# A change to a kernel

A Trainium2 kernel in Tile for eight cores. Each change is traced through the code before it is run; then its result is given, and at the end why.

## The inputs

From the reference program:

~~~python
D_MODEL = 1024
BATCH = 1
SEQ = 2048
DEPTH = 1
N_META = 16
N_HEADS = 16
HEAD_DIM = 64
D_ATTN = N_HEADS * HEAD_DIM
D_CONV = D_MODEL
CONV_K = 31
Q_BLOCK = 128
LN_EPS = 1e-5
DEEPNORM_ALPHA = (2.0 * DEPTH) ** 0.25
DEEPNORM_BETA = (8.0 * DEPTH) ** -0.25
SPLITS = (D_ATTN, D_ATTN, D_ATTN,
          D_ATTN,
          D_CONV, D_CONV,
          D_CONV,
          D_MODEL, D_MODEL)
D_IN = sum(SPLITS)
kernel_name = "stickbreak_conformer_gated_hybrid"
_first_inputs = setup_float32
_narrow_inputs = setup_float32
~~~

The reference program's inputs, by name, type and shape, before any split over the cores:

~~~text
x: bfloat16 [1, 2048, 1024]
meta_tokens: bfloat16 [16, 1024]
emb_ln_g: bfloat16 [1024]
emb_ln_b: bfloat16 [1024]
w_in: bfloat16 [1, 1024, 9216]
dw_w: bfloat16 [1, 31, 1024]
dw_b: bfloat16 [1, 1024]
conv_ln_g: bfloat16 [1, 1024]
conv_ln_b: bfloat16 [1, 1024]
w_attn_out: bfloat16 [1, 1024, 1024]
w_conv_out: bfloat16 [1, 1024, 1024]
w_out: bfloat16 [1, 1024, 1024]
post_ln_g: bfloat16 [1, 1024]
post_ln_b: bfloat16 [1, 1024]
~~~

## The kernel

This version passes the check below.

~~~python
import concourse.bass as bass
from concourse import mybir
AF = mybir.ActivationFunctionType
ALU = mybir.AluOpType
BF = mybir.dt.bfloat16
F32 = mybir.dt.float32
ET = mybir.EngineType
GROUPS = [list(range(8))]
ALPHA = 2.0 ** 0.25
AHI = 1.1875
EPS = 1e-5
SW = 512
def input_shard_spec():
    c8 = ("core_a", "core_b", "hbm")
    return {"dw_w": (None, None, c8), "dw_b": (None, c8)}
def segments(t):
    nb = t + 1
    if t == 15:
        return [(12, 4, False), (8, 4, False), (4, 4, False), (1, 3, False), (0, 1, True)]
    ns = (128 * nb + 16 + 511) // 512
    out, hi = [], nb
    for i in range(ns):
        n = (hi + ns - i - 1) // (ns - i)
        out.append((hi - n, n, i == ns - 1))
        hi -= n
    return out
def kernel(tc, ins, outs):
    nc = tc.nc
    x, out = ins["x"], outs[0]
    w_in = ins["w_in"]
    pid = nc.sync.partition_id()
    with (
        tc.tile_pool(name="const", bufs=1) as cp,
        tc.tile_pool(name="big", bufs=1) as bp,
        tc.tile_pool(name="wk", bufs=2) as wk,
        tc.tile_pool(name="zp", bufs=2, space=bass.MemoryType.PSUM) as zp,
        tc.tile_pool(name="ap", bufs=1, space=bass.MemoryType.PSUM) as app,
        tc.tile_pool(name="fp", bufs=2, space=bass.MemoryType.PSUM) as fp,
        tc.manual_schedule(engines={ET.PE, ET.DVE, ET.Activation, ET.Pool, ET.SP}),
    ):
        xt = wk.tile([128, 2, 1024], BF, name="xt", tag="f4k", bufs=2)
        def load_x(c):
            nc.sync.dma_start(
                out=xt[64 * (c % 2):64 * (c % 2) + 64, c // 2, :],
                in_=x[0, bass.ds(pid * 64 + 512 * c, 64), :])
        load_x(0)
        load_x(1)
        prow = cp.tile([64, 128], BF, name="prow")
        nc.sync.dma_start(out=prow[0:8, :], in_=ins["emb_ln_g"][:].rearrange("(r p) -> r p", p=128))
        nc.sync.dma_start(out=prow[8:16, :], in_=ins["emb_ln_b"][:].rearrange("(r p) -> r p", p=128))
        load_x(2)
        load_x(3)
        mt = wk.tile([16, 1024], BF, name="mt", tag="b2k", bufs=4)
        nc.sync.dma_start(out=mt[:], in_=ins["meta_tokens"][:, :])
        wv = w_in[0].rearrange("(k p) n -> p k n", p=128)
        wp = [bp.tile([128, 8, 128], BF, name="wp%d" % s) for s in range(6)]
        def load_wp(s):
            nc.sync.dma_start(out=wp[s][:], in_=wv[:, :, bass.ds(pid * 128 + 1024 * s, 128)])
        for s in (1, 0, 2):
            load_wp(s)
        ident = cp.tile([128, 128], BF, name="ident")
        nc.gpsimd.memset(ident[:], 0.0)
        nc.gpsimd.affine_select(out=ident[:], in_=ident[:], pattern=[[-1, 128]], compare_op=ALU.not_equal, fill=1.0, base=0, channel_multiplier=1)
        nhalf = cp.tile([128, 1], F32, name="nhalf")
        nc.gpsimd.memset(nhalf[:], -0.5)
        ones_s = [cp.tile([128, 2, SW + 1], F32, name="s%d" % i) for i in range(3)]
        for t in ones_s:
            nc.gpsimd.memset(t[:, :, SW:SW + 1], 1.0)
        selA = cp.tile([128, 2, 128], BF, name="selA")
        mneg = cp.tile([128, 2, 128], BF, name="mneg")
        nc.gpsimd.memset(selA[:], 0.0)
        nc.gpsimd.memset(mneg[:], 0.0)
        for g in range(2):
            for h in range(2):
                v = selA[64 * h:64 * h + 64, g, :]
                nc.gpsimd.affine_select(out=v, in_=v, pattern=[[-1, 128]], compare_op=ALU.not_equal, fill=1.0, base=64 * g, channel_multiplier=1)
        for g in range(2):
            for h in range(2):
                v = mneg[64 * h:64 * h + 64, g, :]
                nc.gpsimd.affine_select(out=v, in_=v, pattern=[[-1, 128]], compare_op=ALU.is_gt, fill=-1.0e9, base=64 * g, channel_multiplier=1)
        i32 = cp.tile([128, 32], BF, name="i32")
        nc.gpsimd.memset(i32[:], 0.0)
        for sh in range(4):
            nc.gpsimd.affine_select(out=i32[:], in_=i32[:], pattern=[[-1, 32]], compare_op=ALU.not_equal, fill=1.0, base=-32 * sh, channel_multiplier=1)
        zer = cp.tile([128, SW + 1], F32, name="zer")
        nc.vector.memset(zer[:], 0.0)
        oinv = cp.tile([128, 128], BF, name="oinv")
        nc.vector.memset(oinv[:], 1.0 / 1024.0)
        ones = cp.tile([128, 128], BF, name="ones")
        nc.vector.memset(ones[:], 1.0)
        wsel = cp.tile([128, 4, 8], BF, name="wsel")
        nc.vector.memset(wsel[:], 0.0)
        vS = bp.tile([128, 17, 128], BF, name="vS")
        nc.vector.memset(vS[:, 16, :], 0.0)
        ihl = cp.tile([128, 2, 128], BF, name="ihl")
        nc.vector.tensor_scalar(ihl[:, 0, :], ident[:], AHI, None, ALU.mult)
        nc.vector.tensor_scalar(ihl[:, 1, :], ident[:], ALPHA - AHI, None, ALU.mult)
        pd = cp.tile([128, 2, 128], F32, name="pd")
        idf = wk.tile([128, 128], F32, name="idf")
        nc.vector.tensor_scalar(idf[:], ident[:], 0.5, None, ALU.mult)
        for e, sgn in ((0, 1.0), (1, -1.0)):
            nc.vector.tensor_scalar(pd[:, e, 0:64], idf[:, 64:128], sgn, None, ALU.mult)
            nc.vector.tensor_scalar(pd[:, e, 64:128], idf[:, 0:64], sgn, None, ALU.mult)
            nc.vector.tensor_tensor(pd[:, e, :], pd[:, e, :], idf[:], ALU.add)
        def veps(var_ap, p):
            ve = wk.tile([128, 1], F32, name="ve", bufs=3)
            nc.vector.tensor_scalar(ve[:p], var_ap, EPS, None, ALU.add)
            return ve
        def rpow(ve, p):
            rs = wk.tile([128, 1], F32, name="rs", bufs=3)
            nc.gpsimd.tensor_tensor(rs[:p], ve[:p], nhalf[:p], ALU.pow)
            return rs
        def rstd(var_ap, p):
            return rpow(veps(var_ap, p), p)
        ptp = fp.tile([128, 16], BF, name="ptp", tag="f")
        nc.tensor.transpose(ptp[:], prow[0:16, :], ident[0:16, 0:16])
        egb = cp.tile([128, 16], F32, name="egb")
        nc.scalar.activation(egb[:], ptp[:], AF.Copy)
        hTl = bp.tile([128, 4, 8, 64], BF, name="hTl")
        hmT = bp.tile([128, 8, 16], BF, name="hmT")
        hg = [bp.tile([128, 8, 512], BF, name="hg%d" % c, tag="k8", bufs=6) for c in range(4)]
        src = [xt[:, 0, :], xt[:, 1, :], mt[:]]
        rows = [128, 128, 16]
        mvs, ves, rss, tps = [None] * 3, [None] * 3, [None] * 3, [None] * 3
        def ln_bn(i):
            p = rows[i]
            st = wk.tile([128, 2, 6], F32, name="st", bufs=3)
            nc.vector.bn_stats(st[:p, 0, :], src[i][:, 0:512])
            nc.vector.bn_stats(st[:p, 1, :], src[i][:, 512:1024])
            mvs[i] = wk.tile([128, 2], F32, name="mv", bufs=3)
            nc.vector.bn_aggr(mvs[i][:p], st[:p])
            ves[i] = veps(mvs[i][:p, 1:2], p)
            rss[i] = rpow(ves[i], p)
        def ln_x(i):
            p = rows[i]
            xn = wk.tile([128, 1024], BF, name="xn", tag="b2k", bufs=4)
            nc.vector.tensor_scalar(xn[:p], src[i], mvs[i][:p, 0:1], rss[i][:p, 0:1], ALU.subtract, ALU.mult)
            ps = tps[i] = zp.tile([128, 2, 4, 256], BF, name="z")
            for k in range(8):
                nc.tensor.transpose(ps[:, k % 2, k // 2, :p], xn[:p, 128 * k:128 * k + 128], ident[:p, :p])
        def ln_out(i):
            p = rows[i]
            for k in range(8):
                v = tps[i][:, k % 2, k // 2, :p]
                if i < 2:
                    v, dst = v.rearrange("p (a i) -> p a i", a=2), hTl[:, 2 * i:2 * i + 2, k, :]
                else:
                    dst = hmT[:, k, :]
                if k % 2 == 0:
                    nc.vector.tensor_scalar(dst, v, egb[:, k:k + 1], egb[:, 8 + k:9 + k], ALU.mult, ALU.add)
                else:
                    nc.scalar.activation(dst, v, AF.Identity, scale=egb[:, k:k + 1], bias=egb[:, 8 + k:9 + k])
        ln_bn(0)
        ln_bn(1)
        ln_x(0)
        ln_out(0)
        ln_x(1)
        ln_bn(2)
        with tc.collective(replica_groups=GROUPS, shared_outs=[t[:] for t in hg], sems=4, stream="hg") as cc:
            incs = []
            for hf in range(2):
                if hf == 1:
                    ln_out(1)
                    ln_x(2)
                    ln_out(2)
                for c in (2 * hf, 2 * hf + 1):
                    incs.append(cc.remote_dma_broadcast_einops(
                        hg[c][:], hTl[:, c, :, :].rearrange("p k i -> p (k i)"),
                        remote_sem=cc.sems[c], repeat="R p f -> S p R f"))
            for c in range(4):
                cc.wait_inc(cc.sems[c], incs[c], acquire=[hg[c][:]])
        for si in (3, 5, 4):
            nc.vector.tensor_copy(wp[si][:, 0, 0:1], hTl[:, 2, 6, 0:1])
            load_wp(si)
        nc.sync.dma_start(out=prow[32:40, :], in_=ins["conv_ln_g"][0].rearrange("(r p) -> r p", p=128))
        nc.sync.dma_start(out=prow[40:48, :], in_=ins["conv_ln_b"][0].rearrange("(r p) -> r p", p=128))
        nc.sync.dma_start(out=prow[48:49, :], in_=ins["dw_b"][:, :])
        for sh in range(4):
            b0 = 1 if sh == 3 else 0
            r0 = 2 - sh + 4 * b0
            for g in range(4):
                nc.sync.dma_start(
                    out=wsel[32 * sh:32 * sh + 32, g, b0:8],
                    in_=ins["dw_w"][0, r0:31:4, 32 * g:32 * g + 32].rearrange("b c -> c b"),
                    allow_slow_non_contiguous=True)
        pgb = []
        for nm in ("post_ln_g", "post_ln_b"):
            t = cp.tile([128, 512], BF, name=nm + "_t")
            for n in range(2):
                nc.sync.dma_start(out=t[64 * n:64 * n + 64, :], in_=ins[nm][0, 512 * n:512 * n + 512].partition_broadcast(64))
            pgb.append(t)
        cgb = cp.tile([128, 17], F32, name="cgb")
        wd = cp.tile([128, 4, 8, 32], BF, name="wd")
        def conv_consts():
            ptc = fp.tile([128, 17], BF, name="ptc", tag="f")
            nc.tensor.transpose(ptc[:], prow[32:49, :], ident[32:49, 32:49])
            nc.scalar.activation(cgb[:], ptc[:], AF.Copy)
            for g in range(4):
                nc.vector.tensor_tensor(
                    wd[:, g], i32[:].unsqueeze(1).to_broadcast([128, 8, 32]),
                    wsel[:, g, :].unsqueeze(2).to_broadcast([128, 8, 32]), ALU.mult)
        wts = {}
        def wload(name, src):
            ts = []
            for i in range(2):
                t = bp.tile([128, 8, 512], BF, name=name, tag="k8", bufs=6)
                nc.sync.dma_start(out=t[:], in_=src[:, :, 512 * i:512 * i + 512])
                ts.append(t)
            wts[name] = lambda k, c0, n: ts[c0 // 512][:, k, c0 % 512:c0 % 512 + n]
        W0 = {"zc": 6144, "ga": 7168, "gc": 8192}
        def load_w0(name):
            wload(name, wv[:, :, W0[name]:W0[name] + 1024])
        def load_sq(name, key):
            wload(name, ins[key][0].rearrange("(k p) n -> p k n", p=128))
        kT = bp.tile([128, 16 + 2048], BF, name="kT")
        qT, szas, uTs, u4s = {}, {}, {}, {}
        def hv(c):
            return hg[c][:].rearrange("p r (k i) -> p r k i", k=8)
        def proj(ps, s, rhs):
            for k in range(8):
                nc.tensor.matmul(ps, lhsT=wp[s][:, k, :], rhs=rhs(k), start=(k == 0), stop=(k == 7))
        rhm = lambda k: hmT[:, k, :]
        def w1_k(c):
            v = hv(c)
            p = fp.tile([128, 512], F32, name="pk", tag="f")
            proj(p[:], 1, lambda k: v[:, :, k, :])
            nc.scalar.activation(kT[:, 16 + 512 * c:528 + 512 * c], p[:], AF.Copy)
            if c == 0:
                p = fp.tile([128, 16], F32, name="pkm", tag="f")
                proj(p[:], 1, rhm)
                nc.scalar.activation(kT[:, 0:16], p[:], AF.Copy)
        def w1_q(c):
            v = hv(c)
            p = fp.tile([128, 512], F32, name="pq", tag="f")
            proj(p[:], 0, lambda k: v[:, :, k, :])
            q = bp.tile([128, 512], BF, name="qT", bufs=3)
            nc.scalar.activation(q[:], p[:], AF.Copy)
            qT[c] = q
        def w1_v(c):
            v = hv(c)
            p = fp.tile([128, 4, 128], F32, name="pv", tag="f")
            for i in range(4):
                for k in range(8):
                    for e in range(2):
                        nc.tensor.matmul(p[64 * e:64 * e + 64, i, :], lhsT=v[:, 2 * i + e, k, :], rhs=wp[2][:, k, :],
                                         start=(k == 0), stop=(k == 7), tile_position=(0, 64 * e), skip_group_check=True)
            nc.scalar.activation(vS[:, 4 * c:4 * c + 4, :], p[:], AF.Copy)
            if c == 0:
                p = fp.tile([16, 128], F32, name="pvm", tag="f")
                for k in range(8):
                    nc.tensor.matmul(p[:], lhsT=hmT[:, k, :], rhs=wp[2][:, k, :], start=(k == 0), stop=(k == 7))
                nc.scalar.activation(vS[0:16, 16, :], p[:], AF.Copy)
        def w1_z(c):
            v = hv(c)
            p = fp.tile([128, 512], F32, name="pz", tag="f")
            proj(p[:], 3, lambda k: v[:, :, k, :])
            sg = wk.tile([128, 512], BF, name="sg", tag="b1k", bufs=6)
            nc.scalar.activation(sg[:], p[:], AF.Sigmoid)
            za = wk.tile([128, 512], BF, name="za", tag="b1k", bufs=6)
            nc.scalar.activation(za[:], p[:], AF.Copy)
            sza = bp.tile([128, 512], BF, name="sza", bufs=4)
            nc.vector.tensor_tensor(sza[:], za[:], sg[:], ALU.mult)
            szas[c] = sza
        def w1_g(c):
            v = hv(c)
            p = fp.tile([128, 512], F32, name="pg", tag="f")
            proj(p[:], 5, lambda k: v[:, :, k, :])
            sg = wk.tile([128, 512], BF, name="sgg", tag="b1k", bufs=6)
            nc.scalar.activation(sg[:], p[:], AF.Sigmoid)
            return sg
        def w1_u(c, sg):
            v = hv(c)
            p = fp.tile([128, 512], F32, name="pu", tag="f")
            proj(p[:], 4, lambda k: v[:, :, k, :])
            ur = wk.tile([128, 512], BF, name="ur", tag="b1k", bufs=6)
            nc.scalar.activation(ur[:], p[:], AF.Copy)
            uT = bp.tile([128, 544], BF, name="uT", bufs=2)
            uTs[c] = uT
            if c == 0:
                pm = fp.tile([128, 2, 16], F32, name="pum", tag="f")
                proj(pm[:, 0, :], 5, rhm)
                proj(pm[:, 1, :], 4, rhm)
                sgm = wk.tile([128, 16], BF, name="sgm")
                nc.scalar.activation(sgm[:], pm[:, 0, :], AF.Sigmoid)
                nc.vector.memset(uT[:, 0:16], 0.0)
                nc.vector.tensor_tensor(uT[:, 16:32], pm[:, 1, :], sgm[:], ALU.mult)
            else:
                nc.vector.tensor_copy(uT[:, 0:32], uTs[c - 1][:, 512:544])
            nc.vector.tensor_tensor(uT[:, 32:544], ur[:], sg[:], ALU.mult)
            u4 = bp.tile([128, 4, 540], BF, name="u4", bufs=2)
            u4s[c] = u4
            for s in range(4):
                for g in range(4):
                    nc.sync.dma_start(out=u4[32 * s:32 * s + 32, g, :], in_=uT[32 * g:32 * g + 32, 4 - s:544 - s])
        later = []
        def a2a(dst, src):
            with tc.collective(replica_groups=GROUPS, shared_outs=[dst], sems=1, stream="a2a") as cc:
                inc = cc.remote_dma_broadcast_einops(dst, src, remote_sem=cc.sems[0], rearrange="R p S f -> S p R f")
                cc.wait_inc(cc.sems[0], inc, acquire=[dst])
        crecv = [bp.tile([128, 2, 8, 64], BF, name="crecv%d" % i) for i in range(2)]
        def conv(c):
            ps = fp.tile([128, 512], F32, name="pc", tag="f")
            for b in range(8):
                for g in range(4):
                    nc.tensor.matmul(ps[32 * g:32 * g + 32, :], lhsT=wd[:, g, b, :], rhs=u4s[c][:, g, 4 * b:4 * b + 512],
                                     start=(b == 0), stop=(b == 7), tile_position=(0, 32 * g))
            cs = wk.tile([128, 8, 64], BF, name="csend", tag="b1k", bufs=6)
            nc.scalar.activation(cs[:].rearrange("p r i -> p (r i)"), ps[:], AF.Identity, bias=cgb[:, 16:17])
            later.append(lambda: a2a(crecv[c // 2][:, c % 2, :, :], cs[:]))
        orecv = [bp.tile([128, 8, 64], BF, name="orecv%d" % c) for c in range(4)]
        cnt = [0]
        chunk_o, chunk_os = {}, {}
        class Unit:
            def __init__(self, t, si, nsegs, b0, nb, meta, prev):
                self.t, self.c, self.si, self.last = t, t // 4, si, si == nsegs - 1
                self.n = 128 * nb + (16 if meta else 0)
                self.k0 = 0 if meta else 16 + 128 * b0
                self.slots = ([(0, 16)] if meta else []) + [((16 if meta else 0) + 128 * i, b0 + i) for i in range(nb)]
                self.prev = prev
                self.ql = slice(128 * (t % 4), 128 * (t % 4) + 128)
            def scores(self):
                n, diag = self.n, self.si == 0
                z = self.z = zp.tile([128, 2, 512], F32, name="z")
                for h in range(2):
                    nc.tensor.matmul(z[:, h, 0:n], lhsT=qT[self.c][64 * h:64 * h + 64, self.ql], rhs=kT[64 * h:64 * h + 64, self.k0:self.k0 + n],
                                     start=True, stop=not diag)
                if diag:
                    for g in range(2):
                        for h in range(2):
                            nc.tensor.matmul(z[:, h, n - 128:n], lhsT=selA[64 * h:64 * h + 64, g, :], rhs=mneg[64 * h:64 * h + 64, g, :],
                                             start=False, stop=(g == 1))
                self.s = ones_s[cnt[0] % 3]
                cnt[0] += 1
                nc.scalar.activation(self.s[:, :, SW - n:SW], z[:, :, 0:n], AF.Sigmoid, scale=-0.125)
            def sticks(self):
                n, lo = self.n, SW - self.n
                e = self.e = bp.tile([128, 2, SW + 1], F32, name="E", bufs=4)
                for h in range(2):
                    src, dst = self.s[:, h, lo:SW + 1], e[:, h, lo:SW + 1]
                    rsrc = bass.AP(src.tensor, src.offset + n, [list(src.ap[0]), [-1, n + 1]])
                    rdst = bass.AP(dst.tensor, dst.offset + n, [list(dst.ap[0]), [-1, n + 1]])
                    init = 1.0 if self.prev is None else self.prev.e[:, h, SW - self.prev.n:SW - self.prev.n + 1]
                    nc.vector.tensor_tensor_scan(rdst, rsrc, zer[:, 0:n + 1], init, ALU.mult, ALU.add)
                a = self.a = wk.tile([128, 2, 512], BF, name="a", bufs=4)
                nc.gpsimd.tensor_tensor(a[:, :, 0:n], e[:, :, lo + 1:SW + 1], e[:, :, lo:SW], ALU.subtract)
            def turn(self):
                ptr = app.tile([128, 4, 2, 128], BF, name="ptr")
                for sl, (off, blk) in enumerate(self.slots):
                    for h in range(2):
                        nc.tensor.transpose(ptr[:, sl, h, :], self.a[:, h, off:off + 128], ident[:])
                m = len(self.slots)
                self.aT = wk.tile([128, 4, 2, 128], BF, name="aT", bufs=3)
                nc.scalar.activation(self.aT[:, 0:m], ptr[:, 0:m], AF.Copy)
            def values(self):
                c, tt = self.c, self.t % 4
                if tt == 0 and self.si == 0:
                    chunk_o[c] = app.tile([128, 4, 128], F32, name="o")
                    chunk_os[c] = wk.tile([128, 8, 64], BF, name="osend", bufs=2)
                o = chunk_o[c][:, tt, :]
                m = len(self.slots)
                for sl, (off, blk) in enumerate(self.slots):
                    for h in range(2):
                        nc.tensor.matmul(o[64 * h:64 * h + 64], lhsT=vS[:, blk, 64 * h:64 * h + 64], rhs=self.aT[:, sl, h, :],
                                         start=(self.si == 0 and sl == 0), stop=(self.last and sl == m - 1),
                                         tile_position=(0, 64 * h), skip_group_check=True)
                if self.last:
                    os = chunk_os[c][:].rearrange("p r i -> p (r i)")
                    nc.vector.tensor_tensor(os[:, self.ql], o, szas[c][:, self.ql], ALU.mult)
                    if tt == 3:
                        later.append(lambda: a2a(orecv[c][:], chunk_os[c][:]))
        units = []
        for t in range(16):
            segs = segments(t)
            prev = None
            for si, (b0, nb, meta) in enumerate(segs):
                prev = Unit(t, si, len(segs), b0, nb, meta, prev)
                units.append(prev)
        gates = {}
        def w0(name):
            w = wts[name]
            g = bp.tile([128, 8, 256], BF, name=name + "g")
            gates[name] = g
            for o2 in range(4):
                ps = fp.tile([128, 2, 256], F32, name="pw0", tag="f")
                for e in range(2):
                    o = 2 * o2 + e
                    for k in range(8):
                        nc.tensor.matmul(ps[:, e, :], lhsT=w(k, 128 * o, 128), rhs=hTl[:, :, k, :],
                                         start=(k == 0), stop=(k == 7))
                dst = g[:, 2 * o2:2 * o2 + 2, :]
                if name == "zc":
                    sg = wk.tile([128, 2, 256], BF, name="sgc", tag="b1k", bufs=6)
                    nc.scalar.activation(sg[:], ps[:], AF.Sigmoid)
                    nc.scalar.activation(dst, ps[:], AF.Copy)
                    nc.vector.tensor_tensor(dst, dst, sg[:], ALU.mult)
                else:
                    nc.scalar.activation(dst, ps[:], AF.Sigmoid)
                yield 2.1
        cz = {}
        def cpath(hf):
            cr = crecv[hf]
            ps = fp.tile([128, 2, 64], F32, name="pmean", tag="f")
            for r in range(8):
                nc.tensor.matmul(ps[:], lhsT=oinv[:], rhs=cr[:, :, r, :], start=(r == 0), stop=(r == 7))
            mean = wk.tile([128, 2, 64], BF, name="mean")
            nc.scalar.activation(mean[:], ps[:], AF.Copy)
            cc = wk.tile([128, 8, 2, 64], BF, name="ccen", tag="b2k", bufs=4)
            for c2 in range(2):
                nc.vector.tensor_tensor(cc[:, :, c2, :], cr[:, c2], mean[:, c2, :].unsqueeze(1).to_broadcast([128, 8, 64]), ALU.subtract)
            sq = wk.tile([128, 8, 128], BF, name="csq", tag="b2k", bufs=4)
            ccf = cc[:].rearrange("p r a b -> p r (a b)")
            nc.vector.tensor_tensor(sq[:], ccf, ccf, ALU.mult)
            yield None
            ps2 = fp.tile([128, 1], F32, name="pvar", tag="f")
            for r in range(8):
                nc.tensor.matmul(ps2[:], lhsT=sq[:, r, :], rhs=oinv[:, 0:1], start=(r == 0), stop=(r == 7))
            rs = rstd(ps2[:], 128)
            yield None
            dg = wk.tile([128, 128], BF, name="dg")
            nc.vector.tensor_scalar(dg[:], ident[:], rs[:, 0:1], None, ALU.mult)
            ps3 = fp.tile([128, 128], F32, name="prs", tag="f")
            nc.tensor.matmul(ps3[:], lhsT=ones[:], rhs=dg[:], start=True, stop=True)
            rsb = wk.tile([128, 128], BF, name="rsb")
            nc.scalar.activation(rsb[:], ps3[:], AF.Copy)
            cb = wk.tile([128, 8, 128], BF, name="cb", tag="b2k", bufs=4)
            nc.vector.tensor_tensor(cb[:], ccf, rsb[:].unsqueeze(1).to_broadcast([128, 8, 128]), ALU.mult)
            for r in range(8):
                nc.vector.tensor_scalar(cb[:, r], cb[:, r], cgb[:, r:r + 1], cgb[:, 8 + r:9 + r], ALU.mult, ALU.add)
            sg = wk.tile([128, 8, 128], BF, name="csg", tag="b2k", bufs=4)
            nc.scalar.activation(sg[:], cb[:], AF.Sigmoid)
            t = bp.tile([128, 8, 128], BF, name="cz%d" % hf)
            nc.vector.tensor_tensor(sg[:], sg[:], cb[:], ALU.mult)
            nc.vector.tensor_tensor(t[:], sg[:], gates["zc"][:, :, 128 * hf:128 * hf + 128], ALU.mult)
            cz[hf] = t
            yield None
        yc = {}
        def yc_mm(hf):
            w = wts["co"]
            t = bp.tile([128, 8, 128], BF, name="yc%d" % hf)
            yc[hf] = t
            for o4 in range(2):
                ps = fp.tile([128, 4, 128], F32, name="pyc", tag="f")
                for e in range(4):
                    o = 4 * o4 + e
                    for k in range(8):
                        nc.tensor.matmul(ps[:, e, :], lhsT=w(k, 128 * o, 128), rhs=cz[hf][:, k, :], start=(k == 0), stop=(k == 7))
                yr = wk.tile([128, 4, 128], BF, name="yr", tag="b1k", bufs=6)
                nc.scalar.activation(yr[:], ps[:], AF.Copy)
                nc.vector.tensor_tensor(t[:, 4 * o4:4 * o4 + 4, :], yr[:], gates["gc"][:, 4 * o4:4 * o4 + 4, 128 * hf:128 * hf + 128], ALU.mult)
                yield 2.1
        def ya_mm(c):
            w = wts["ao"]
            hf, c2 = c // 2, c % 2
            ps = fp.tile([128, 8, 64], F32, name="pya", tag="f")
            for o in range(8):
                for k in range(8):
                    nc.tensor.matmul(ps[:, o, :], lhsT=w(k, 128 * o, 128), rhs=orecv[c][:, k, :], start=(k == 0), stop=(k == 7))
            t = wk.tile([128, 8, 64], BF, name="yat", tag="b1k", bufs=6)
            if c < 3:
                nc.scalar.activation(t[:], ps[:], AF.Copy)
                nc.vector.tensor_tensor(t[:], t[:], gates["ga"][:, :, 64 * c:64 * c + 64], ALU.mult)
            else:
                nc.vector.tensor_tensor(t[:], ps[:], gates["ga"][:, :, 64 * c:64 * c + 64], ALU.mult)
            h2 = wk.tile([128, 8, 64], BF, name="h2", bufs=2)
            nc.vector.tensor_tensor(h2[:], t[:], yc[hf][:, :, 64 * c2:64 * c2 + 64], ALU.add)
            return h2
        def out_mm(c, h2):
            w = wts["o"]
            ps = fp.tile([128, 4, 128], F32, name="pout", tag="f")
            for k in range(4):
                for e in range(2):
                    for n in range(2):
                        nc.tensor.matmul(ps[64 * n:64 * n + 64, k, :], lhsT=hTl[:, c, 4 * n + k, :], rhs=ihl[:, e, :],
                                         start=(k == 0 and e == 0), stop=False, tile_position=(0, 64 * n), skip_group_check=True)
            pf = ps[:].rearrange("p k f -> p (k f)")
            for k in range(8):
                for n in range(2):
                    nc.tensor.matmul(pf[64 * n:64 * n + 64, :], lhsT=h2[:, k, :], rhs=w(k, 512 * n, 512), start=False, stop=(k == 7),
                                     tile_position=(0, 64 * n), skip_group_check=True)
            if c == 3:
                return pf
            r = wk.tile([128, 512], F32, name="rsum", tag="b2k", bufs=4)
            nc.scalar.activation(r[:], pf, AF.Copy)
            return r[:]
        def out_stats(r):
            st = wk.tile([128, 6], F32, name="st1")
            nc.vector.bn_stats(st[:], r)
            mv = wk.tile([128, 2], F32, name="mv1")
            nc.vector.bn_aggr(mv[:], st[:])
            return mv
        def out_rstd(mv):
            pm = fp.tile([128, 3], F32, name="pm", tag="f")
            nc.tensor.matmul(pm[:, 0:2], lhsT=pd[:, 0, :], rhs=mv[:], start=True, stop=True)
            nc.tensor.matmul(pm[:, 2:3], lhsT=pd[:, 1, :], rhs=mv[:, 0:1], start=True, stop=True)
            m3 = wk.tile([128, 3], F32, name="m3")
            nc.vector.tensor_copy(m3[:], pm[:])
            vv = wk.tile([128, 1], F32, name="vv")
            nc.vector.scalar_tensor_tensor(vv[:], m3[:, 2:3], m3[:, 2:3], m3[:, 1:2], ALU.mult, ALU.add)
            return m3, rstd(vv[:], 128)
        ogs = {}
        def out_send(c, r, m3, rs):
            t1 = wk.tile([128, 512], F32, name="lnt", tag="b2k", bufs=4)
            ot = wk.tile([128, 512], BF, name="ot", tag="b1k", bufs=6)
            nc.vector.scalar_tensor_tensor(t1[:], r, m3[:, 0:1], pgb[0][:], ALU.subtract, ALU.mult)
            nc.vector.scalar_tensor_tensor(ot[:], t1[:], rs[:, 0:1], pgb[1][:], ALU.mult, ALU.add)
            def ship():
                if c < 2:
                    ogs[c] = bp.tile([128, 8, 512], BF, name="og", tag="k8", bufs=6)
                og = ogs[c % 2]
                with tc.collective(replica_groups=GROUPS, shared_outs=[og[:]], sems=1, stream="out") as cc:
                    inc = cc.remote_dma_broadcast_einops(og[:], ot[:], remote_sem=cc.sems[0], repeat="R p f -> S p R f")
                    cc.wait_inc(cc.sems[0], inc, acquire=[og[:]])
                for n in range(2):
                    nc.sync.dma_start(
                        out=out[0, 512 * c:512 * c + 512, 512 * n:512 * n + 512].rearrange("(r i) n -> i r n", r=8),
                        in_=og[64 * n:64 * n + 64, :, :])
            later.append(ship)
        h2s = {}
        def ya_step(c):
            h2s[c] = ya_mm(c)
            yield 2.4
        def out_tail(c, r):
            mv = out_stats(r)
            yield None
            m3, rs = out_rstd(mv)
            yield None
            out_send(c, r, m3, rs)
        def out_step(c):
            r = out_mm(c, h2s[c])
            sides.append(out_tail(c, r))
            yield 2.7
        def kqv(c):
            w1_k(c)
            yield 2.1
            w1_q(c)
            yield 2.1
            w1_v(c)
            yield 2.3
        def zug(c):
            w1_z(c)
            yield 2.1
            sg = w1_g(c)
            yield 2.1
            w1_u(c, sg)
            yield 2.2
        def one(f, cost):
            f()
            yield cost
        sides = []
        def fill0():
            yield from zug(0)
            load_w0("zc")
            yield from kqv(1)
        def fill1():
            yield from zug(1)
            yield from one(conv_consts, 0.1)
            load_w0("gc")
            yield from kqv(2)
            yield from one(lambda: conv(0), 2.4)
            yield from zug(2)
        def fill2():
            yield from kqv(3)
            yield from zug(3)
            load_w0("ga")
            yield from one(lambda: conv(1), 2.4)
            yield from w0("zc")
            load_sq("co", "w_conv_out")
            sides.append(cpath(0))
            yield from one(lambda: conv(2), 2.4)
            yield from w0("gc")
            load_sq("ao", "w_attn_out")
            yield from one(lambda: conv(3), 2.4)
        def fill3():
            yield from yc_mm(0)
            for i, v in enumerate(w0("ga")):
                if i == 2:
                    sides.append(cpath(1))
                yield v
            load_sq("o", "w_out")
            yield from ya_step(0)
            yield from ya_step(1)
            yield from yc_mm(1)
            yield from out_step(0)
            yield from out_step(1)
        def flush():
            while later:
                later.pop(0)()
        class Filler:
            def __init__(self, gen):
                self.g, self.debt = gen, 0.0
            def slot(self, cost):
                for side in list(sides):
                    if next(side, "end") == "end":
                        sides.remove(side)
                self.debt += cost
                while self.debt > 0:
                    v = next(self.g, None)
                    if v is None:
                        return
                    self.debt -= v
            def rest(self):
                for _ in self.g:
                    pass
        for _ in kqv(0):
            pass
        costs = [13.2, 22.0, 38.5, 26.0]
        pairs = [units[i:i + 2] for i in range(0, len(units), 2)]
        fills = [fill0, fill1, fill2, fill3]
        filler, cur = Filler(fill0()), 0
        need = [sum(u.n for u in units if u.c == c) for c in range(4)]
        for m in range(len(pairs) + 2):
            new = pairs[m] if m < len(pairs) else []
            mid = pairs[m - 1] if 1 <= m <= len(pairs) else []
            old = pairs[m - 2] if m >= 2 else []
            flush()
            for u in new:
                if u.c != cur:
                    filler.rest()
                    cur = u.c
                    filler = Filler(fills[cur]())
                u.scores()
            for u in old:
                u.values()
            for u in new:
                u.sticks()
            share = sum(costs[u.c] * u.n / need[u.c] for u in new)
            parts = max(1, len(mid))
            for u in mid:
                u.turn()
                filler.slot(share / parts)
            if not mid:
                filler.slot(share)
            if m == len(pairs) - 1:
                filler.rest()
        flush()
        for c in (2, 3):
            h2s[c] = ya_mm(c)
            r = out_mm(c, h2s[c])
            m3, rs = out_rstd(out_stats(r))
            out_send(c, r, m3, rs)
            flush()
        while sides:
            filler.slot(0)
            flush()
~~~

## The check

Each version is built for the chip and then run in the instruction-level simulator with its race detector on. The run must end, and the outputs must be finite and agree with the reference within bounds. A version can fail by a data race, a semaphore race, a deadlock, NaN or inf, wrong values, a read of memory that it has not written, or a refusal by the build. The simulator fills memory that was never written with NaN and refuses most reads of bytes that still belong to an earlier tile. Tile gives a tile its slot at its first write; tiles of one tag take their slots in the order in which the code first writes them, while other ready work may be reordered; a deadlock over slots is found when the kernel is built.

## Change 1, to the kernel above

~~~diff
--- before.py
+++ after.py
@@ -1,5 +1,6 @@
 import concourse.bass as bass
 from concourse import mybir
+from concourse.libnrt import PhysicalAddress, get_dma_mask_from_physical, logical_to_physical_core_id
 AF = mybir.ActivationFunctionType
 ALU = mybir.AluOpType
 BF = mybir.dt.bfloat16
@@ -130,48 +131,51 @@
             mvs[i] = wk.tile([128, 2], F32, name="mv", bufs=3)
             nc.vector.bn_aggr(mvs[i][:p], st[:p])
             ves[i] = veps(mvs[i][:p, 1:2], p)
-            rss[i] = rpow(ves[i], p)
         def ln_x(i):
             p = rows[i]
             xn = wk.tile([128, 1024], BF, name="xn", tag="b2k", bufs=4)
             nc.vector.tensor_scalar(xn[:p], src[i], mvs[i][:p, 0:1], rss[i][:p, 0:1], ALU.subtract, ALU.mult)
             ps = tps[i] = zp.tile([128, 2, 4, 256], BF, name="z")
-            for k in range(8):
+            for k in (0, 2, 4, 6, 1, 3, 5, 7):
                 nc.tensor.transpose(ps[:, k % 2, k // 2, :p], xn[:p, 128 * k:128 * k + 128], ident[:p, :p])
         def ln_out(i):
             p = rows[i]
             for k in range(8):
                 v = tps[i][:, k % 2, k // 2, :p]
-                if i < 2:
-                    v, dst = v.rearrange("p (a i) -> p a i", a=2), hTl[:, 2 * i:2 * i + 2, k, :]
-                else:
-                    dst = hmT[:, k, :]
-                if k % 2 == 0:
-                    nc.vector.tensor_scalar(dst, v, egb[:, k:k + 1], egb[:, 8 + k:9 + k], ALU.mult, ALU.add)
-                else:
-                    nc.scalar.activation(dst, v, AF.Identity, scale=egb[:, k:k + 1], bias=egb[:, 8 + k:9 + k])
+                pieces = [(v[:, 64 * a:64 * a + 64], hTl[:, 2 * i + a, k, :]) for a in range(2)] if i < 2 else [(v, hmT[:, k, :])]
+                for v, dst in pieces:
+                    if k % 2 == 0:
+                        nc.vector.tensor_scalar(dst, v, egb[:, k:k + 1], egb[:, 8 + k:9 + k], ALU.mult, ALU.add)
+                    else:
+                        nc.scalar.activation(dst, v, AF.Identity, scale=egb[:, k:k + 1], bias=egb[:, 8 + k:9 + k])
+        def wp_after(si, c):
+            nc.vector.tensor_copy(wp[si][:, 0, 0:1], hTl[:, c, 6, 0:1])
+            load_wp(si)
         ln_bn(0)
+        rss[0] = rpow(ves[0], 128)
         ln_bn(1)
+        rss[1] = rpow(ves[1], 128)
         ln_x(0)
         ln_out(0)
         ln_x(1)
-        ln_bn(2)
         with tc.collective(replica_groups=GROUPS, shared_outs=[t[:] for t in hg], sems=4, stream="hg") as cc:
             incs = []
             for hf in range(2):
                 if hf == 1:
                     ln_out(1)
-                    ln_x(2)
-                    ln_out(2)
+                    wp_after(3, 2)
+                    ln_bn(2)
                 for c in (2 * hf, 2 * hf + 1):
                     incs.append(cc.remote_dma_broadcast_einops(
                         hg[c][:], hTl[:, c, :, :].rearrange("p k i -> p (k i)"),
                         remote_sem=cc.sems[c], repeat="R p f -> S p R f"))
             for c in range(4):
                 cc.wait_inc(cc.sems[c], incs[c], acquire=[hg[c][:]])
-        for si in (3, 5, 4):
-            nc.vector.tensor_copy(wp[si][:, 0, 0:1], hTl[:, 2, 6, 0:1])
-            load_wp(si)
+        rss[2] = rpow(ves[2], 16)
+        ln_x(2)
+        ln_out(2)
+        wp_after(5, 3)
+        wp_after(4, 3)
         nc.sync.dma_start(out=prow[32:40, :], in_=ins["conv_ln_g"][0].rearrange("(r p) -> r p", p=128))
         nc.sync.dma_start(out=prow[40:48, :], in_=ins["conv_ln_b"][0].rearrange("(r p) -> r p", p=128))
         nc.sync.dma_start(out=prow[48:49, :], in_=ins["dw_b"][:, :])
@@ -297,6 +301,7 @@
             with tc.collective(replica_groups=GROUPS, shared_outs=[dst], sems=1, stream="a2a") as cc:
                 inc = cc.remote_dma_broadcast_einops(dst, src, remote_sem=cc.sems[0], rearrange="R p S f -> S p R f")
                 cc.wait_inc(cc.sems[0], inc, acquire=[dst])
+        convs = set()
         crecv = [bp.tile([128, 2, 8, 64], BF, name="crecv%d" % i) for i in range(2)]
         def conv(c):
             ps = fp.tile([128, 512], F32, name="pc", tag="f")
@@ -306,7 +311,7 @@
                                      start=(b == 0), stop=(b == 7), tile_position=(0, 32 * g))
             cs = wk.tile([128, 8, 64], BF, name="csend", tag="b1k", bufs=6)
             nc.scalar.activation(cs[:].rearrange("p r i -> p (r i)"), ps[:], AF.Identity, bias=cgb[:, 16:17])
-            later.append(lambda: a2a(crecv[c // 2][:, c % 2, :, :], cs[:]))
+            later.append(lambda: (a2a(crecv[c // 2][:, c % 2, :, :], cs[:]), convs.add(c)))
         orecv = [bp.tile([128, 8, 64], BF, name="orecv%d" % c) for c in range(4)]
         cnt = [0]
         chunk_o, chunk_os = {}, {}
@@ -363,11 +368,15 @@
                         nc.tensor.matmul(o[64 * h:64 * h + 64], lhsT=vS[:, blk, 64 * h:64 * h + 64], rhs=self.aT[:, sl, h, :],
                                          start=(self.si == 0 and sl == 0), stop=(self.last and sl == m - 1),
                                          tile_position=(0, 64 * h), skip_group_check=True)
-                if self.last:
+                if self.last and tt == 3:
                     os = chunk_os[c][:].rearrange("p r i -> p (r i)")
-                    nc.vector.tensor_tensor(os[:, self.ql], o, szas[c][:, self.ql], ALU.mult)
-                    if tt == 3:
-                        later.append(lambda: a2a(orecv[c][:], chunk_os[c][:]))
+                    of = chunk_o[c][:].rearrange("p a q -> p (a q)")
+                    if c < 3:
+                        ob = wk.tile([128, 512], BF, name="ob", tag="b1k", bufs=6)
+                        nc.scalar.activation(ob[:], of, AF.Copy)
+                        of = ob[:]
+                    nc.vector.tensor_tensor(os, of, szas[c][:], ALU.mult)
+                    later.append(lambda: a2a(orecv[c][:], chunk_os[c][:]))
         units = []
         for t in range(16):
             segs = segments(t)
@@ -399,11 +408,15 @@
         cz = {}
         def cpath(hf):
             cr = crecv[hf]
+            while 2 * hf + 1 not in convs:
+                yield None
+            yield None
             ps = fp.tile([128, 2, 64], F32, name="pmean", tag="f")
             for r in range(8):
                 nc.tensor.matmul(ps[:], lhsT=oinv[:], rhs=cr[:, :, r, :], start=(r == 0), stop=(r == 7))
             mean = wk.tile([128, 2, 64], BF, name="mean")
             nc.scalar.activation(mean[:], ps[:], AF.Copy)
+            yield None
             cc = wk.tile([128, 8, 2, 64], BF, name="ccen", tag="b2k", bufs=4)
             for c2 in range(2):
                 nc.vector.tensor_tensor(cc[:, :, c2, :], cr[:, c2], mean[:, c2, :].unsqueeze(1).to_broadcast([128, 8, 64]), ALU.subtract)
@@ -411,21 +424,28 @@
             ccf = cc[:].rearrange("p r a b -> p r (a b)")
             nc.vector.tensor_tensor(sq[:], ccf, ccf, ALU.mult)
             yield None
+            yield None
             ps2 = fp.tile([128, 1], F32, name="pvar", tag="f")
             for r in range(8):
                 nc.tensor.matmul(ps2[:], lhsT=sq[:, r, :], rhs=oinv[:, 0:1], start=(r == 0), stop=(r == 7))
-            rs = rstd(ps2[:], 128)
+            ve = wk.tile([128, 1], F32, name="cve")
+            nc.scalar.activation(ve[:], ps2[:], AF.Copy, bias=EPS)
+            rs = rpow(ve, 128)
             yield None
             dg = wk.tile([128, 128], BF, name="dg")
             nc.vector.tensor_scalar(dg[:], ident[:], rs[:, 0:1], None, ALU.mult)
+            yield None
+            yield None
             ps3 = fp.tile([128, 128], F32, name="prs", tag="f")
             nc.tensor.matmul(ps3[:], lhsT=ones[:], rhs=dg[:], start=True, stop=True)
             rsb = wk.tile([128, 128], BF, name="rsb")
             nc.scalar.activation(rsb[:], ps3[:], AF.Copy)
+            yield None
             cb = wk.tile([128, 8, 128], BF, name="cb", tag="b2k", bufs=4)
             nc.vector.tensor_tensor(cb[:], ccf, rsb[:].unsqueeze(1).to_broadcast([128, 8, 128]), ALU.mult)
             for r in range(8):
                 nc.vector.tensor_scalar(cb[:, r], cb[:, r], cgb[:, r:r + 1], cgb[:, 8 + r:9 + r], ALU.mult, ALU.add)
+            yield None
             sg = wk.tile([128, 8, 128], BF, name="csg", tag="b2k", bufs=4)
             nc.scalar.activation(sg[:], cb[:], AF.Sigmoid)
             t = bp.tile([128, 8, 128], BF, name="cz%d" % hf)
@@ -507,13 +527,22 @@
                 if c < 2:
                     ogs[c] = bp.tile([128, 8, 512], BF, name="og", tag="k8", bufs=6)
                 og = ogs[c % 2]
-                with tc.collective(replica_groups=GROUPS, shared_outs=[og[:]], sems=1, stream="out") as cc:
-                    inc = cc.remote_dma_broadcast_einops(og[:], ot[:], remote_sem=cc.sems[0], repeat="R p f -> S p R f")
-                    cc.wait_inc(cc.sems[0], inc, acquire=[og[:]])
-                for n in range(2):
-                    nc.sync.dma_start(
-                        out=out[0, 512 * c:512 * c + 512, 512 * n:512 * n + 512].rearrange("(r i) n -> i r n", r=8),
-                        in_=og[64 * n:64 * n + 64, :, :])
+                with tc.collective(replica_groups=GROUPS, shared_outs=[og[:]], sems=1, stream="out%d" % c) as cc:
+                    for arm in tc.SwitchCoreId([ET.Pool]):
+                        rank = arm.logical % 8
+                        node4 = int(arm) // 128
+                        phys = [logical_to_physical_core_id(arm.logical - rank + r, node4, trn_type="TRN2") for r in range(8)]
+                        masks = [get_dma_mask_from_physical(p, phys[0]) for p in phys]
+                        pa = PhysicalAddress.from_phys(phys[0])
+                        cc.remote_dma(og[:, rank, :], ot[:], remote_sem=cc.sems[0], pid=pa.pnc, routing_id=pa.rid,
+                                      dma_engine_mask=masks[rank])
+                        if rank == 0:
+                            cc.wait_inc(cc.sems[0], sum(bin(m).count("1") for m in masks), acquire=[og[:]])
+                with tc.If(pid == 0):
+                    for n in range(2):
+                        nc.sync.dma_start(
+                            out=out[0, 512 * c:512 * c + 512, 512 * n:512 * n + 512].rearrange("(r i) n -> i r n", r=8),
+                            in_=og[64 * n:64 * n + 64, :, :])
             later.append(ship)
         h2s = {}
         def ya_step(c):
@@ -559,29 +588,36 @@
             yield from one(lambda: conv(0), 2.4)
             yield from zug(2)
         def fill2():
+            yield from one(lambda: conv(1), 2.4)
             yield from kqv(3)
+            sides.append(cpath(0))
+            yield from w0("zc")
+            load_w0("ga")
             yield from zug(3)
-            load_w0("ga")
-            yield from one(lambda: conv(1), 2.4)
-            yield from w0("zc")
             load_sq("co", "w_conv_out")
-            sides.append(cpath(0))
             yield from one(lambda: conv(2), 2.4)
             yield from w0("gc")
             load_sq("ao", "w_attn_out")
             yield from one(lambda: conv(3), 2.4)
         def fill3():
-            yield from yc_mm(0)
             for i, v in enumerate(w0("ga")):
-                if i == 2:
+                if i == 1:
                     sides.append(cpath(1))
                 yield v
             load_sq("o", "w_out")
+            while 0 not in cz:
+                yield None
+            yield from yc_mm(0)
             yield from ya_step(0)
             yield from ya_step(1)
+            yield from out_step(0)
+            while 1 not in cz:
+                yield None
             yield from yc_mm(1)
-            yield from out_step(0)
             yield from out_step(1)
+        def fill4():
+            yield from ya_step(2)
+            yield from out_step(2)
         def flush():
             while later:
                 later.pop(0)()
@@ -589,9 +625,7 @@
             def __init__(self, gen):
                 self.g, self.debt = gen, 0.0
             def slot(self, cost):
-                for side in list(sides):
-                    if next(side, "end") == "end":
-                        sides.remove(side)
+                self.step()
                 self.debt += cost
                 while self.debt > 0:
                     v = next(self.g, None)
@@ -599,11 +633,16 @@
                         return
                     self.debt -= v
             def rest(self):
-                for _ in self.g:
-                    pass
+                for v in self.g:
+                    if v is None:
+                        self.step()
+            def step(self):
+                for side in list(sides):
+                    if next(side, "end") == "end":
+                        sides.remove(side)
         for _ in kqv(0):
             pass
-        costs = [13.2, 22.0, 38.5, 26.0]
+        costs = [12.5, 20.5, 37.0, 26.0]
         pairs = [units[i:i + 2] for i in range(0, len(units), 2)]
         fills = [fill0, fill1, fill2, fill3]
         filler, cur = Filler(fill0()), 0
@@ -623,7 +662,7 @@
                 u.values()
             for u in new:
                 u.sticks()
-            share = sum(costs[u.c] * u.n / need[u.c] for u in new)
+            share = sum(costs[u.c] * u.n / need[u.c] for u in new) if new else 5.0
             parts = max(1, len(mid))
             for u in mid:
                 u.turn()
@@ -632,13 +671,12 @@
                 filler.slot(share)
             if m == len(pairs) - 1:
                 filler.rest()
+                filler = Filler(fill4())
         flush()
-        for c in (2, 3):
-            h2s[c] = ya_mm(c)
-            r = out_mm(c, h2s[c])
-            m3, rs = out_rstd(out_stats(r))
-            out_send(c, r, m3, rs)
-            flush()
+        h2s[3] = ya_mm(3)
+        r3 = out_mm(3, h2s[3])
+        m3, rs = out_rstd(out_stats(r3))
         while sides:
             filler.slot(0)
-            flush()
+        out_send(3, r3, m3, rs)
+        flush()
~~~

### Trace

1. Hunks in order.
- Import of three routing helpers.
- `ln_bn` loses `rpow`. `ln_x` transposes even k, then odd k, into `z` (two PSUM banks). `ln_out` splits each move in two for i < 2. `wp_after` is new.
- Prologue: `rss[0]` and `rss[1]` are computed early. `ln_bn(2)` and `wp_after(3, 2)` move into the collective. `rss[2]`, `ln_x(2)`, `ln_out(2)` and loads 5 and 4 follow it.
- `convs` is filled when a conv a2a flushes.
- `values` multiplies once per chunk, through `ob` (tag `b1k`) when c < 3.
- `cpath` gains yields and `cve`, written by ScalarE.
- `ship` sends to rank 0 only, on streams `out%d`. `out` is written under `tc.If(pid == 0)`.
- `fill2` and `fill3` are reordered, `fill4` is new, `rest` steps the sides, and the tail changes.

2. Prologue. `z` is [128,2,4,256] bf16, so k%2 selects a 2 KiB bank. VectorE reads bank 0 and ScalarE bank 1, as the k%2 branch says. Pieces for i=1, a=0,1 go to `hTl[:, 2:4, k, :]`, each 64 wide, covering the old destination. For i=2 there are 16 columns into `hmT`. `ve`, `mv` and `rs` have three buffers for three rows. `ves[2]` is written by `ln_bn(2)` before `rss[2] = rpow(ves[2], 16)`, and `hmT` is written before `kqv(0)` emits `rhm`. The third `z` takes a slot that `ln_out(0)` has freed.

3. Is anything unwritten read by `wp_after`? `wp_after(3, 2)` reads `hTl[:, 2, 6, 0:1]`, written by `ln_out(1)` with k=6. `wp_after(5, 3)` reads slice 3, from the same call. Each DMA then overwrites all of `wp[si]`, and Tile orders that pair.

4. Does `o` survive until tt=3? `chunk_o[c]` is [128,4,128] fp32, exactly one bank. Each t opens with `start=(self.si == 0 and sl == 0)`. The Trainium skill's PSUM page says such a start clears bits and not data, over the bank and written quadrants. Earlier tt columns are finished sums and are not accumulated into again, so their data stays. With c=3 VectorE reads PSUM once and `szas` from SBUF: one PSUM input, legal. The next chunk's first write waits for the `ob` copy because `app` has one buffer.

5. Can the generators spin for ever? Units per chunk are 5, 9, 13, 17: 44 units, 22 pairs. Chunk 2 starts at m=7, where `fill2` emits `conv(1)`. Its a2a flushes at m=8, so `convs` holds 1. With shares near 2.85, `cpath(0)` is appended in m=8's second slot. Its ten calls run from m=9 to m=13: `cc` in m=10, `cb` in the first slot of m=13, `cz[0]` in the second. `w0("zc")` finishes in m=9, before the gate is read.
Pair 13 holds units 26 and 27, so `rest` there emits whatever remains of `fill2`, and `conv(3)` flushes by m=14. `cpath(1)` is appended at m=13, waits, then runs m=14 to m=18. Both `while ... not in cz` loops can end, since `rest` steps sides on `None`.

6. Could `b2k` (four slots) lock? In the order cc, sq, r, lnt, cb, `cb` could not take the slot of `cc`, which it reads, but `sq` is consumed by then and leaves its slot. `cc` of half 1 is written at m=15, and `cb` in m=18's first slot. With shares near 1.53, `fill3` reaches `out_step(0)` in m=18's first slot, after that slot's `self.step()`. `lnt` needs three more side steps, about m=19. The order is therefore cc, sq, cb, r0, sg, lnt. At `sg`, `sq` and `cc` are both already consumed, `sq` by the `pvar` matmuls and `cc` by `cb`. Halves 0 and 1 do not overlap either: `cb` at m=13, next `cc` at m=15.

7. `k8` has six slots. `ga` is loaded before `zug(3)`, which reads `hg[3]`. Three more slots are free or freeing: `hg[2]` after `zug(2)`, and the two of `zc` after `w0("zc")`. Even if one ga tile waited for `hg[3]`, its remaining readers are PE matmuls that need no later SP load. At `og`, `co`, `ao` and `o` hold all six. `ship(0)` flushes at about m=20, after both halves of `yc_mm(1)` at m=19, so `co` is released by earlier instructions.

8. `b1k` has six slots. The tightest run is `conv(0)`, `zug(2)`, `conv(1)` in m=7: cs, sg, za, sgg, ur, cs, exactly six before the next flush. The `ob` of chunk 1's last unit (unit 13, pair 6) comes in `values` at m=8, after `flush()` has emitted the a2a of cs. It closes.

9. `u4` and `uT` have two buffers. `conv(1)` now precedes `zug(3)`, freeing slot 1 before `u4s[3]`; `conv(0)` precedes `zug(2)`. `qT` 3 follows chunk 0.

10. Tail and the `f` slots. At m=22, slot one runs `ya_step(2)` and `out_step(2)` (2.5−2.4 leaves debt 0.1). Slot two runs stats. m=23 runs `out_rstd` for c=2 and `out_send` for c=1. Then pf of c=3 stays in PSUM while only `out_send(2)` remains in sides, which takes no PSUM. `m3` with two buffers holds c=2 and c=3 only. It closes.

11. `cve`: ScalarE computes Copy plus immediate EPS from PSUM into SBUF; GpSimd `pow` then reads SBUF only. Legal.

12. `ship`. Each arm writes `og[:, rank, :]` on rank 0's core, eight disjoint slots of 512. Rank 0 waits for `sum(bin(m).count("1") for m in masks)`, every sender's engine bits, with `acquire=[og[:]]`, before the SP reads under `pid == 0`. For c=2, `ogs[0]` is reused. `shared_outs=[og[:]]` is the declaration under which the earlier read must finish; the readiness code is not printed. Other ranks receive no data in `og` and announce no count of their own.

13. Is `out` written everywhere it is read? Ranks 1 to 7 no longer write `out`. Which cores' outputs are compared is not printed. Rank 0 writes all 2048 rows and 1024 columns.

14. Weighing: slots, banks, operands and generator exits close. The riskiest new access is the remote write into rank 0's `og`, closed by the summed-mask wait with `acquire`. What remains open is step 13 and unseen collective code; neither shows a failure in the printed lines. Forecast: it passes.

Verdict before the run: it passes the check (chance of passing: 66 in 100).

### Result

The version passed the check.

## Why change 1 passed

A near version read memory that it had not written, or went out of bounds:

~~~text
concourse.bass_interp.WorkerFailure: Worker process crashed during simulation: 1 (exit code 1), 2 (exit code 1), 4 (exit code 1), 5 (exit code 1), 6 (exit code 1), 7 (exit code 1)
Worker 1 raised RuntimeError: Attempt to read data for sbuf tensor crecv1_368 (id: 59) accessed memory that's partially uninitialized
(The other workers' errors are in this exception's `raised`, and on stderr.)
~~~

From that version to this one:

~~~diff
--- before.py
+++ after.py
@@ -302,4 +302,5 @@
                 inc = cc.remote_dma_broadcast_einops(dst, src, remote_sem=cc.sems[0], rearrange="R p S f -> S p R f")
                 cc.wait_inc(cc.sems[0], inc, acquire=[dst])
+        convs = set()
         crecv = [bp.tile([128, 2, 8, 64], BF, name="crecv%d" % i) for i in range(2)]
         def conv(c):
@@ -311,5 +312,5 @@
             cs = wk.tile([128, 8, 64], BF, name="csend", tag="b1k", bufs=6)
             nc.scalar.activation(cs[:].rearrange("p r i -> p (r i)"), ps[:], AF.Identity, bias=cgb[:, 16:17])
-            later.append(lambda: a2a(crecv[c // 2][:, c % 2, :, :], cs[:]))
+            later.append(lambda: (a2a(crecv[c // 2][:, c % 2, :, :], cs[:]), convs.add(c)))
         orecv = [bp.tile([128, 8, 64], BF, name="orecv%d" % c) for c in range(4)]
         cnt = [0]
@@ -408,4 +409,7 @@
         def cpath(hf):
             cr = crecv[hf]
+            while 2 * hf + 1 not in convs:
+                yield None
+            yield None
             ps = fp.tile([128, 2, 64], F32, name="pmean", tag="f")
             for r in range(8):
@@ -524,5 +528,5 @@
                     ogs[c] = bp.tile([128, 8, 512], BF, name="og", tag="k8", bufs=6)
                 og = ogs[c % 2]
-                with tc.collective(replica_groups=GROUPS, shared_outs=[og[:]], sems=1, stream="out") as cc:
+                with tc.collective(replica_groups=GROUPS, shared_outs=[og[:]], sems=1, stream="out%d" % c) as cc:
                     for arm in tc.SwitchCoreId([ET.Pool]):
                         rank = arm.logical % 8
@@ -535,8 +539,9 @@
                         if rank == 0:
                             cc.wait_inc(cc.sems[0], sum(bin(m).count("1") for m in masks), acquire=[og[:]])
-                for n in range(2):
-                    nc.sync.dma_start(
-                        out=out[0, 512 * c:512 * c + 512, 512 * n:512 * n + 512].rearrange("(r i) n -> i r n", r=8),
-                        in_=og[64 * n:64 * n + 64, :, :])
+                with tc.If(pid == 0):
+                    for n in range(2):
+                        nc.sync.dma_start(
+                            out=out[0, 512 * c:512 * c + 512, 512 * n:512 * n + 512].rearrange("(r i) n -> i r n", r=8),
+                            in_=og[64 * n:64 * n + 64, :, :])
             later.append(ship)
         h2s = {}
~~~

The place most likely to break was `cpath(1)`, which reads all of `crecv[1]` in `rhs=cr[:, :, r, :]`. Tile orders a read only after writes the code has already emitted. The write is the a2a that `conv(2)` and `conv(3)` put in `later`, emitted only by `flush()`. `fill3` now appends `cpath(1)` at `i == 1`, soon after `conv(3)` ends `fill2`.

The near version started `cpath` with no gate and died with "sbuf tensor crecv1_368 ... partially uninitialized". By the printed costs the `conv(3)` half was still queued when the `pmean` matmuls were emitted. The shares of m=7 to m=12 come to about 34.28, and the steps of `fill2` before `conv(3)` cost 34.5, so `rest` emits `conv(3)` in m=13, after that step's `flush()`. `cpath(1)` is appended in the first slot of m=13 and, without the gate, emits `pmean` in the second, before the flush of m=14. The message does not name the reader, but `pmean` is the first reader of `crecv[1]`. Here `while 2 * hf + 1 not in convs` holds the generator until the lambda has run `a2a(...)` and then `convs.add(c)`. The queue is first in, first out, so `conv(2)`'s half is emitted earlier too, and `acquire=[dst]` makes the read wait for the arrivals. The `wait_inc` executes nothing itself: it holds this core's accesses of `dst` that come after it in the code, not those before it, so a read emitted before the a2a is held by nothing.

The second risk is that only rank 0 receives `og`. Its SP reads now stand under `tc.If(pid == 0)`, and the count announced in the rank 0 arm holds them after the join. The near version read `og` on every core; no run shows whether that alone would fail, since the printed message names only `crecv1`. The stream name changes too, from `out` to `out%d`, and no run isolates that.

On a chip. No chip run of this version is shown, and a pass in the simulator leaves that open.

The trace in hindsight. The forecast was right. Step 5 decided it, placing `conv(3)`'s flush before `cpath(1)`; it treated the `convs` gate mainly as a possible endless loop and did not say that it keeps the read of `crecv[1]` behind its write. Step 12 closes the `og` read correctly. Step 8 is false in its placing: the order cs, sg, za, sgg, ur, cs is right, but by the printed costs `conv(0)` falls in m=4's second slot and its a2a is emitted by the flush of m=5, `zug(2)` follows in m=5 and m=6, and only `conv(1)` falls in m=7. The six tiles do not stand before one flush, so the slots are less tight than it says. Steps 5, 6, 7 and 10 rest on hand-run filler costs, and two placings are false without changing the outcome: in step 7 the first half of `yc_mm(1)` falls in m=18's second slot, not m=19, and in step 10 `out_send` for c=1 falls in m=21's second slot, not m=23. The result settles step 13's doubt about `out` for this check.

To carry over. When a change moves a reader of a buffer filled by a deferred call, check that the call is emitted before the reader's first instruction, and that a read of a buffer received on one rank stays on that rank.
